# A change to a kernel

A Trainium2 kernel in raw Bass. Each change is traced through the code before it is run; then its result is given, and at the end why.

## The inputs

From the reference program:

~~~python
D_MODEL = 1024
BATCH = 1
SEQ = 1024
DEPTH = 1
GRID_W = 64
CTX_LEN = 256
N_HEADS = 8
N_KV_HEADS = 2
HEAD_DIM = 128
Q_PER_KV = N_HEADS // N_KV_HEADS
ATTN_WIDTH = N_HEADS * HEAD_DIM
KV_WIDTH = N_KV_HEADS * HEAD_DIM
WINDOW = 128
BLOCK = 128
ROPE_THETA = 10000.0
D_RNN = D_MODEL
N_LRU_BLOCKS = 16
LRU_BLOCK = D_RNN // N_LRU_BLOCKS
LRU_C = 8.0
LRU_CONV_W = 4
LRU_CONV_LEFT = 2
N_DIRS = 2
D_FF = 3 * D_MODEL
FFN_CONV_W = 3
N_MOD = 6
EPS = 1e-6
NEG_INF = -1e30
IN_SPLITS = (D_RNN, D_RNN, ATTN_WIDTH, KV_WIDTH, KV_WIDTH, D_MODEL, D_MODEL)
D_IN = sum(IN_SPLITS)
kernel_name = 'hybrid_rglru_swa_convffn_prefix_dit'
_drawn_inputs = setup_inputs
def setup_inputs(seed: int = 0) -> dict:
    key = jax.random.key(seed)
    ks = jax.random.split(key, 32)
    def nrm(k, shape, scale):
        return jax.random.normal(k, shape, jnp.float32) * scale
    u = jax.random.uniform(ks[14], (DEPTH, N_DIRS, D_RNN), jnp.float32, 0.9, 0.999)
    a0 = u ** (1.0 / LRU_C)
    return {
        'x': nrm(ks[0], (BATCH, SEQ, D_MODEL), 1.0),
        'c': nrm(ks[1], (BATCH, D_MODEL), 1.0),
        'ctx': nrm(ks[2], (BATCH, CTX_LEN, D_MODEL), 1.0),
        'c_ctx': nrm(ks[3], (D_MODEL,), 1.0),
        'w_mod': nrm(ks[4], (DEPTH, D_MODEL, N_MOD * D_MODEL), 0.5 * D_MODEL ** -0.5),
        'b_mod': nrm(ks[5], (DEPTH, N_MOD * D_MODEL), 0.02),
        'norm1_w': 1.0 + nrm(ks[6], (DEPTH, D_MODEL), 0.02),
        'w_in': nrm(ks[7], (DEPTH, D_MODEL, D_IN), D_MODEL ** -0.5),
        'lru_conv_w': nrm(ks[8], (DEPTH, LRU_CONV_W, D_RNN), LRU_CONV_W ** -0.5),
        'lru_conv_b': nrm(ks[9], (DEPTH, D_RNN), 0.02),
        'gate_a_w': nrm(ks[10], (DEPTH, N_DIRS, N_LRU_BLOCKS, LRU_BLOCK, LRU_BLOCK), LRU_BLOCK ** -0.5),
        'gate_a_b': nrm(ks[11], (DEPTH, N_DIRS, D_RNN), 0.02),
        'gate_x_w': nrm(ks[12], (DEPTH, N_DIRS, N_LRU_BLOCKS, LRU_BLOCK, LRU_BLOCK), LRU_BLOCK ** -0.5),
        'gate_x_b': nrm(ks[13], (DEPTH, N_DIRS, D_RNN), 0.02),
        'lru_lambda': jnp.log(a0) - jnp.log1p(-a0),
        'sink_logit': nrm(ks[15], (DEPTH, N_HEADS), 0.5),
        'w_o_rnn': nrm(ks[16], (DEPTH, D_RNN, D_MODEL), D_RNN ** -0.5),
        'w_o_attn': nrm(ks[17], (DEPTH, ATTN_WIDTH, D_MODEL), ATTN_WIDTH ** -0.5),
        'w_out': nrm(ks[18], (DEPTH, D_MODEL, D_MODEL), D_MODEL ** -0.5),
        'norm2_w': 1.0 + nrm(ks[19], (DEPTH, D_MODEL), 0.02),
        'w_up': nrm(ks[20], (DEPTH, D_MODEL, 2 * D_FF), D_MODEL ** -0.5),
        'ffn_conv_w': nrm(ks[21], (DEPTH, FFN_CONV_W, 2 * D_FF), FFN_CONV_W ** -0.5),
        'ffn_conv_b': nrm(ks[22], (DEPTH, 2 * D_FF), 0.02),
        'w_down': nrm(ks[23], (DEPTH, D_FF, D_MODEL), D_FF ** -0.5),
        'final_norm_w': 1.0 + nrm(ks[24], (D_MODEL,), 0.02),
    }
def setup_inputs(seed=0):
    import zlib
    import numpy as np
    out = dict(_drawn_inputs(seed))
    spreads = {}
    factors = {'ctx': 2.918,
     'norm1_w': 6.571,
     'gate_a_b': 21.744,
     'gate_x_b': 8.0,
     'sink_logit': 8.0,
     'norm2_w': 8.0,
     'ffn_conv_b': 8.0,
     'final_norm_w': 8.028}
    for name, (base, spread) in spreads.items():
        noise = np.random.default_rng([zlib.crc32(name.encode()), seed]).standard_normal(out[name].shape)
        drawn = base * np.exp(spread * noise) if base else spread * noise
        out[name] = __import__('jax').numpy.asarray(drawn.astype(out[name].dtype))
    for name, factor in factors.items():
        out[name] = (out[name] * factor).astype(out[name].dtype)
    return out
~~~

## The kernel

This version passes the check below. Parts that the changes do not touch are left out, as marked.

~~~python
import numpy as np
import concourse.bass as bass
from concourse import mybir
from contextlib import ExitStack
P = 128
D_MODEL, SEQ, CTX = 1024, 1024, 256
GRID_W, N_HEADS, HEAD_DIM, N_KV = 64, 8, 128, 2
Q_PER_KV = N_HEADS // N_KV
KV_WIDTH = N_KV * HEAD_DIM
D_FF = 3 * D_MODEL
LRU_BLOCK, LRU_C, N_MOD = 64, 8.0, 6
EPS, NEG = 1e-6, -1e30
ROPE_THETA = 10000.0
KC = D_MODEL // P
XT = SEQ // P
TT = XT + CTX // P
ALL = CTX + SEQ
HALF = 512
FC = D_FF // P
GRP = 3
NG = FC // GRP
REST = (N_MOD - 2) * D_MODEL
# ... lines 23 to 28 left out
C_GAB, C_GXB, C_LAM, C_N2, C_FN, C_FCB = 112, 128, 144, 160, 168, 176
C_FCW = 224
N_COL = C_FCW + 3 * 2 * FC
W_RC, W_V, W_K = 0, 8, 10
W_S1, W_S2, W_Q, W_S4, W_S5, W_S6 = 12, 28, 44, 52, 68, 76
A_RC, A_V, A_K = 0, 8, 11
A_S1, A_S2, A_Q, A_S4, A_S5, A_S6 = 15, 31, 47, 55, 71, 79
A_ST2, A_UP0 = 79, 80
PER_G = 2 * GRP + KC
PER_2 = 2 * PER_G
A_ST3 = A_UP0 + NG * PER_G
# ... lines 40 to 54 left out
    before = np.where(k >= q, 0.0, NEG).astype(np.float32)
    after = np.where(k <= q, 0.0, NEG).astype(np.float32)
    return np.stack([before, after], 1)
def build(nc, D, out):
# ... lines 59 to 61 left out
    mult, add, sub = ALU.mult, ALU.add, ALU.subtract
    SCALE = float(HEAD_DIM) ** -0.5
    CONST = 16512
    RING = CONST + 6144
    HX = RING + 6 * 4096
    B = HX + 65536
    at = {}
    def sb(name, off, shape, dt=f32):
        at[name] = (off, off + (2 if dt == bf16 else 4) * int(np.prod(shape[1:])))
        assert at[name][1] <= 229368, name
        return nc.alloc_sbuf_tensor_at(name, shape, dt, offset=off)
# ... lines 73 to 78 left out
    ident = const("ident", [P, P])
    ones = const("ones", [P, P])
    masks = const("masks", [P, 2, P])
    pcol = const("pcol", [P, N_COL])
    silu2 = const("silu2", [P, KC, 2])
    sgm2 = const("sgm2", [P, 2 * KC])
    mod_x = const("mod_x", [P, 2, KC])
# ... lines 86 to 90 left out
    ss = const("ss", [P, TT])
    rms = const("rms", [P, TT])
    rstd0 = const("rstd0", [P, TT])
    sink = const("sink", [P, N_HEADS])
    nsink = const("nsink", [P, N_HEADS])
    epsc = const("epsc", [P, 1])
# ... lines 97 to 108 left out
    hx_hi = sb("hx_hi", HX, [P, KC, SEQ], f32r)
    hx_lo = sb("hx_lo", HX + 32768, [P, KC, SEQ], f32r)
    NXB = 6
# ... lines 112 to 116 left out
    xnT = sb("xnT", B, [P, KC, ALL])
    hc_hi = sb("hc_hi", B + 40960, [P, KC, CTX], f32r)
    hc_lo = sb("hc_lo", B + 49152, [P, KC, CTX], f32r)
    NWM = 4
# ... lines 121 to 129 left out
    racc = sb("racc", B + 57344, [P, REST])
# ... lines 131 to 148 left out
    yq = sb("yq", B, [P, N_HEADS, SEQ])
    khi = sb("khi", B + 32768, [P, N_KV, ALL], f32r)
    klo = sb("klo", B + 43008, [P, N_KV, ALL], f32r)
    vf = sb("vf", B + 53248, [P, TT, KV_WIDTH])
    vc_hi = sb("vc_hi", B + 63488, [P, CTX // P, KV_WIDTH], f32r)
    vc_lo = sb("vc_lo", B + 65536, [P, CTX // P, KV_WIDTH], f32r)
    vl_hi = sb("vl_hi", B + 67584, [P, 3, P], f32r)
    vl_lo = sb("vl_lo", B + 69120, [P, 3, P], f32r)
# ... lines 157 to 164 stand in the diff
    prob = [sb(f"prob{s}", B + 91136 + 10240 * s, [P, Q_PER_KV, NKB * P]) for s in range(2)]
    pt_hi = sb("pt_hi", B + 70656, [P, NKB, HALF], f32r)
    pt_lo = sb("pt_lo", B + 80896, [P, NKB, HALF], f32r)
    xres = [sb(f"xres{s}", B + 98304 + 4096 * s, [P, SEQ]) for s in range(2)]
    sqb = sb("sqb", B + 106496, [P, SEQ])
    ssum = sb("ssum", B + 110592, [P, SEQ])
    rstd = sb("rstd", B + 98304, [P, SEQ])
    nrm = [sb(f"nrm{s}", B + 102400 + 4096 * s, [P, SEQ]) for s in range(2)]
    g_hi = [sb(f"g_hi{p}", HX + 24576 * p, [P, GRP, SEQ], f32r) for p in range(2)]
# ... lines 174 to 182 stand in the diff
    t1_d = nc.dram_tensor("t1_scratch", [KC, P, SEQ], f32).ap()
    ctx = ExitStack()
    with ctx:
        acc = [ctx.enter_context(nc.psum_tensor(f"acc{s}", [P, SEQ], f32)) for s in range(2)]
        gp = ctx.enter_context(nc.psum_tensor("gp", [P, 4 * HALF], f32))
        names = """row_loaded par_loaded par_T par_col c_sig silu_ready lru_e lru_w consts_set sq_done rms_done
        rn_done xn_done raw_T xn_T xT_copied xnT_copied modrow_done modrow_copied modT_done
        modT_read hx_hi_c hx_lo_c hx_hi_x hx_lo_x mt_done mod_ready
        acc_full k_copied k_rope ksv_stored v_copied ctx_conv ctx_centre rest_acc rest_sum rest_ready
        w_hi w_ready g_loaded g_zero g_hi_s g_ready
        xc_centre xc_ready xc_hi xc_lo gate_full gate_read ix_done ex_done th_done sq2_done m_done root_done b_done
        scan_done gelu_done y_done y_hi_s y_lo_s sig_done t1_done q_copied q_swap q_cos q_sin q_rope
# ... lines 195 to 201 stand in the diff
        wr_loaded = [ctx.enter_context(nc.semaphore(f"wr_loaded{s}")) for s in range(2)]
        w_loaded = [ctx.enter_context(nc.semaphore(f"w_loaded{s}")) for s in range(2)]
        xT_stored = [ctx.enter_context(nc.semaphore(f"xT_stored{s}")) for s in range(2)]
        acc_read = [ctx.enter_context(nc.semaphore(f"acc_read{s}")) for s in range(2)]
        k_swap = [ctx.enter_context(nc.semaphore(f"k_swap{s}")) for s in range(2)]
        t1_stored = [ctx.enter_context(nc.semaphore(f"t1_stored{s}")) for s in range(2)]
        t1_loaded = [ctx.enter_context(nc.semaphore(f"t1_loaded{s}")) for s in range(2)]
        xr_loaded = [ctx.enter_context(nc.semaphore(f"xr_loaded{s}")) for s in range(2)]
        out_stored = [ctx.enter_context(nc.semaphore(f"out_stored{s}")) for s in range(2)]
        def wait(eng, sem, value):
# ... lines 212 to 217 stand in the diff
        def slot_read(eng, a0, per=0, i=0):
            w = wait if eng is nc.gpsimd else (lambda e, sem, v: e.wait_ge(sem, v))
            w(eng, acc_read[a0 % 2], a0 // 2 + 1 + per // 2 * i)
# ... lines 221 to 227 left out
        def units(eng, step, finish):
# ... lines 229 to 235 left out
            last = XT - 1
# ... lines 237 to 247 left out
        def _(sp):
# ... lines 249 to 361 left out
            for s in range(2):
                load_w(col(w_in, COL_GB, s), W_S4 + 2 * s)
                load_w(col(w_oa, 0, s), W_S4 + 2 * s + 1)
                if s == 0:
                    sp.wait_ge(S["o_read"], N_KV * XT)
                    for e in range(2):
                        sp.wait_ge(t1_stored[e], 16 * KC // 2)
                load_t1(s, s)
            with sp.Fori(1, KC // 2) as i:
                for s in range(2):
                    load_w(col(w_in, COL_GB + P * s, 2 * i), W_S4 + 2 * s, per=4, i=i)
                    load_w(col(w_oa, P * s, 2 * i), W_S4 + 2 * s + 1, per=4, i=i)
                    wait(sp, S["merged"], 2 * i + s - 1)
                    load_t1(2 * i + s, s)
            def load_xres(m, s):
                sp.dma_start(xres[s][:, :], xT_d[m]).then_inc(xr_loaded[s], 16)
            for m in range(KC):
                load_w(col(w_out, 0, m), W_S5 + m)
                if m == 0:
                    sp.wait_ge(S["merged"], KC)
# ... lines 382 to 391 left out
            def load_down(g, n0, i=0):
                for m in range(KC):
# ... lines 394 to 399 stand in the diff
                    load_down(2 * i + e, W_S6 + 4 * GRP + e * PER_G, i)
            tail = W_S6 + 2 * GRP + PER_2 * (NG // 2 - 1)
            load_up(NG - 1, tail)
# ... lines 403 to 410 stand in the diff
        def _(pool):
            def ones_of(k):
                return ones[:, :].rearrange("p (o n) -> p o n", o=1).to_broadcast([P, k, P])
            def split_w(n0, kc=KC, last_use=None, per=0, i=0):
                s = n0 % 2
                wait(pool, w_loaded[s], 16 * (n0 // 2 + 1) + 16 * (per // 2) * i)
                if last_use is not None:
                    full(pool, last_use, per, i)
                nc.gpsimd.tensor_tensor(whi[s][:, 0:kc, :], wst[s][:, 0:kc, :], ones_of(kc), mult).then_inc(S["w_hi"], 1)
                pool.wait_ge(S["w_hi"], n0 + 1 + per * i)
                nc.gpsimd.tensor_tensor(wlo[s][:, 0:kc, :], wst[s][:, 0:kc, :], whi[s][:, 0:kc, :], sub)\
                    .then_inc(S["w_ready"], 1)
            nc.gpsimd.memset(ones[:, :], 1.0).then_inc(S["consts_set"], 1)
            nc.gpsimd.memset(epsc[:, :], EPS).then_inc(S["consts_set"], 1)
# ... lines 425 to 430 left out
            pool.wait_ge(S["rest_acc"], KC)
# ... lines 432 to 463 left out
            with pool.Fori(0, KC) as i:
                split_w(W_S2 + 2, last_use=A_S2, per=2, i=i)
                split_w(W_S2 + 3, last_use=A_S2 + 1, per=2, i=i)
# ... lines 467 to 474 stand in the diff
            nc.gpsimd.tensor_tensor(vc_lo[:, :, :], vf[:, 0:2, :], vc_hi[:, :, :], sub).then_inc(S["vc_s"], 1)
            def split_queries(n, kh, u):
# ... lines 477 to 483 left out
                nc.gpsimd.tensor_tensor(q_lo[:, :, :], q, q_hi[:, :, :], sub).then_inc(S["q_s"], 1)
            def split_values(n, kh, u):
# ... lines 486 to 493 left out
                nc.gpsimd.tensor_tensor(vl_lo[:, lo:3, :], v, vl_hi[:, lo:3, :], sub).then_inc(S["v_s"], 1)
            def norm_probs(n, kh, u):
                edge = isinstance(n, int) and n in (0, XT - 1)
                wait(pool, S["s_rden"], 2 * u + 2)
# ... lines 498 to 509 stand in the diff
            with pool.Fori(0, KC) as i:
                split_w(W_S4 + 2, last_use=A_S4, per=2, i=i)
                split_w(W_S4 + 3, last_use=A_S4 + 1, per=2, i=i)
            def add_square(m, base):
                pool.wait_ge(S["sqx_done"], base + m + 1)
                if m == 0:
                    nc.gpsimd.tensor_scalar(ssum[:, :], sqb[:, :], 1.0, None, mult).then_inc(S["ssx_done"], 1)
                else:
                    pool.wait_ge(S["ssx_done"], base + m)
                    nc.gpsimd.tensor_tensor(ssum[:, :], ssum[:, :], sqb[:, :], add).then_inc(S["ssx_done"], 1)
# ... lines 520 to 532 left out
            with pool.Fori(0, NG // 2 - 1) as i:
                split_group(2 * GRP, 2 * GRP, KC, i)
                split_group(2 * GRP + PER_G, 2 * GRP, KC, i)
            tail = 2 * GRP + PER_2 * (NG // 2 - 1)
            split_group(tail, 2 * GRP, KC)
            split_group(tail + PER_G, 0, 2)
# ... lines 539 to 545 stand in the diff
            def three(out_ap, w_h, w_l, x_h, x_l, first, last):
                mm(out_ap, w_h, x_h, start=first, stop=False)
                mm(out_ap, w_h, x_l, start=False, stop=False)
                return mm(out_ap, w_l, x_h, start=False, stop=last)
            def weights(n0, per=0, i=0):
                pe.wait_ge(S["w_ready"], n0 + 1 + per * i)
            def slot_free(a0, per=0, i=0):
                slot_read(pe, a0 - 2, per, i)
            def half(a0, n0, h, x_h, x_l, kc=KC, width=HALF, paced=None):
                s = n0 % 2
                o = acc[a0 % 2][:, HALF * h:HALF * h + width]
                for k in range(kc):
                    if paced is not None:
                        pe.wait_ge(S[paced], k + 1)
                    last = three(o, whi[s][:, k, :], wlo[s][:, k, :], x_h[:, k, HALF * h:HALF * h + width],
                                 x_l[:, k, HALF * h:HALF * h + width], k == 0, k == kc - 1)
                return last
            def product(a0, n0, x_h, x_l, kc=KC, per=0, i=0, paced=None):
# ... lines 564 to 566 left out
                half(a0, n0, 1, x_h, x_l, kc).then_inc(S["acc_full"], 1)
# ... lines 568 to 570 left out
            nc.tensor.transpose(acc[0][:, 256:384], prow[2][:, :], ident[:, :]).then_inc(S["par_T"], 1)
            pe.wait_ge(S["par_col"], 4)
            for t in range(TT):
                pe.wait_ge(x_loaded[t % NXB], 16 * (t // NXB + 1))
                if t >= 2:
                    if t >= 3:
                        pe.wait_ge(S["xT_copied"], t - 2)
                    for k in range(KC):
                        last = nc.tensor.transpose(acc[0][:, P * k:P * (k + 1)], xtile[t % NXB][:, P * k:P * (k + 1)],
                                                   ident[:, :])
                    last.then_inc(S["raw_T"], 1)
                if t < KC:
                    pe.wait_ge(wm_loaded[t % NWM], 16 * (t // NWM + 1))
                    pe.wait_ge(S["silu_ready"], 2)
                    for b in range(4):
                        last = mm(gp[0:2, HALF * b:HALF * (b + 1)], silu2[:, t, :], wmod[t % NWM][:, HALF * b:HALF * (b + 1)],
# ... lines 587 to 591 left out
                for k in range(KC):
                    last = nc.tensor.transpose(acc[1][:, P * k:P * (k + 1)], xn[t % 2][:, P * k:P * (k + 1)], ident[:, :])
# ... lines 594 to 596 left out
            for j in range(2 * KC):
                last = nc.tensor.transpose(acc[0][:, 2 * j:2 * j + 2], mrow[0:2, P * j:P * (j + 1)], ident[0:2, 0:2])
            last.then_inc(S["modT_done"], 1)
            pe.wait_ge(S["mod_ready"], 4)
            pe.wait_ge(S["xnT_copied"], TT)
            for n in range(KC):
# ... lines 603 to 605 left out
                half(A_RC + n, W_RC + n, 0, hc_hi, hc_lo, width=CTX, paced="hx_lo_c" if n == 0 else None)\
                    .then_inc(S["acc_full"], 1)
            weights(W_V + 1)
            for t in range(TT):
# ... lines 610 to 612 left out
                if t == 2:
                    pe.wait_ge(S["hx_lo_x"], KC)
                x_h, x_l, c0 = (hc_hi, hc_lo, P * t) if t < 2 else (hx_hi, hx_lo, P * (t - 2))
                o = acc[a % 2][:, KV_WIDTH * (t % 4):KV_WIDTH * (t % 4 + 1)]
                for k in range(KC):
                    last = three(o, x_h[:, k, c0:c0 + P], x_l[:, k, c0:c0 + P], whi2[:, :, k, :], wlo2[:, :, k, :],
                                 k == 0, k == KC - 1)
                if t % 4 == 3 or t == TT - 1:
                    last.then_inc(S["acc_full"], 1)
            for kh in range(N_KV):
# ... lines 623 to 634 stand in the diff
                    pe.wait_ge(S["xc_lo"], c + 1)
                if not (isinstance(c, int) and c == 0 and q == 0):
                    pe.wait_ge(S["gate_read"], 4 * c + q)
                for c0, c1 in ((0, 512), (512, 1024), (1024, ALL)):
                    last = three(gp[:, c0:c1], ghi[:, q, :], glo[:, q, :], xch[:, c0:c1], xcl[:, c0:c1], True, True)
# ... lines 640 to 645 stand in the diff
                    weights(W_S1 + j, 2, i)
                    slot_free(A_S1 + j, 2, i)
                    half(A_S1 + j, W_S1 + j, 0, hx_hi, hx_lo)
                    gate(i - 1, 2 * j)
                    half(A_S1 + j, W_S1 + j, 1, hx_hi, hx_lo).then_inc(S["acc_full"], 1)
# ... lines 651 to 656 left out
            with pe.Fori(1, KC) as i:
                product(A_S2, W_S2, hx_hi, hx_lo, per=2, i=i)
                product(A_S2 + 1, W_S2 + 1, y_hi, y_lo, per=2, i=i)
            with pe.Fori(0, KC // 2) as i:
                product(A_Q, W_Q, hx_hi, hx_lo, per=2, i=i)
                product(A_Q + 1, W_Q + 1, hx_hi, hx_lo, per=2, i=i)
# ... lines 663 to 670 stand in the diff
                pair = gp[:, 1024 * (h % 2):1024 * (h % 2) + 1024]
                if not (isinstance(u, int) and u == 0 and h < 2):
                    pe.wait_ge(S["s_exp"], 4 * u + h - 1)
                if is_edge(n):
                    c0, o0, w = CTX + (0 if n == 0 else P * (n - 1)), 256, 256
# ... lines 676 to 686 left out
                three(pair[:, 512:768], q_hi[:, h, :], q_lo[:, h, :], keys(khi, 0, CTX), keys(klo, 0, CTX), True, True)\
                    .then_inc(S["s_full"], 1)
            def flip(n, kh, u, j):
                nb = 4 if is_edge(n) else 5
                if j >= nb:
# ... lines 692 to 697 stand in the diff
                    pe.wait_ge(S["n_dve"], u + 1)
                if not (isinstance(t, int) and t < 2):
                    pe.wait_ge(S["pt_lo_s"], t - 1)
                kb = j + 1 if is_edge(n) else j
                for h in range(Q_PER_KV):
                    last = nc.tensor.transpose(acc[0][:, HALF * par + P * h:HALF * par + P * (h + 1)],
                                               prob[kh][:, h, P * kb:P * (kb + 1)], ident[:, :])
                last.then_inc(S["pt_full"], 1)
            def weigh(n, kh, u):
# ... lines 707 to 712 left out
                for j in range(nb):
# ... lines 714 to 719 left out
                    last = three(o, v_h, v_l, pt_hi[:, kb, :], pt_lo[:, kb, :], j == 0, j == nb - 1)
                last.then_inc(S["o_full"], 1)
# ... lines 722 to 747 left out
            def statistics(a0, ready):
                slot_free(a0)
                pe.wait_ge(S["ssx_done"], ready)
                for h in range(2):
                    last = mm(acc[a0 % 2][:, HALF * h:HALF * (h + 1)], ones[:, :], ssum[:, HALF * h:HALF * (h + 1)],
                              start=True, stop=True)
                last.then_inc(S["acc_full"], 1)
# ... lines 755 to 758 left out
            def down(j0, p, prods, i=0):
                pe.wait_ge(S["f_lo"], prods)
# ... lines 761 to 763 left out
            with pe.Fori(0, NG // 2 - 1) as i:
                for e in range(2):
                    up(2 * GRP + e * PER_G, i)
                    down(4 * GRP + e * PER_G, e, GRP * (2 * i + e + 1), i)
            tail = 2 * GRP + PER_2 * (NG // 2 - 1)
# ... lines 769 to 783 stand in the diff
                return nc.scalar.activation(o, x, f, **kw)
            act.wait_ge(S["par_col"], 4)
            act_of(sgm2[:, :], pcol[:, 0:2 * KC], ACT.Sigmoid).then_inc(S["c_sig"], 1)
            act.wait_ge(S["lru_e"], 1)
            act_of(lru[:, 1, :], lru[:, 0, :], ACT.Exp, scale=-1.0).then_inc(S["lru_e"], 1)
            act.wait_ge(S["consts_set"], 2)
            def copy_raw(t):
                act.wait_ge(S["raw_T"], t - 1)
                if t >= 4:
                    act.wait_ge(xT_stored[t % 2], 16 * (t // 2 - 1))
                act_of(xTs[t % 2][:, :, :], acc[0][:, :].rearrange("p (k n) -> p k n", k=KC), ACT.Copy).then_inc(S["xT_copied"], 1)
                act.wait_ge(S["xT_copied"], t - 1)
                act.dma_start(xT_d.rearrange("k p n -> p k n")[:, :, P * (t - 2):P * (t - 1)], xTs[t % 2][:, :, :])\
                    .then_inc(xT_stored[t % 2], 16)
            for t in range(TT):
# ... lines 799 to 801 left out
                act_of(squares0[:, :], xtile[t % NXB][:, :], ACT.Square, accum_out=ss[:, t:t + 1]).then_inc(S["sq_done"], 1)
                act.wait_ge(S["sq_done"], t + 1)
                act_of(rms[:, t:t + 1], ss[:, t:t + 1], ACT.Sqrt, scale=1.0 / D_MODEL, bias=epsc[:, 0:1]).then_inc(S["rms_done"], 1)
# ... lines 805 to 808 left out
            act_of(mrow[0:2, :], gp[0:2, :], ACT.Copy).then_inc(S["modrow_copied"], 1)
            def high_w(n0, last_use=None):
# ... lines 811 to 813 left out
                act_of(whi[n0 % 2][:, :, :], wst[n0 % 2][:, :, :], ACT.Copy).then_inc(S["w_hi"], 1)
            high_w(W_RC)
            high_w(W_RC + 1)
            act.wait_ge(S["xnT_copied"], TT)
            act.wait_ge(S["mod_ready"], 4)
# ... lines 819 to 836 stand in the diff
                high_w(n + 2, A_RC + n)
            act.wait_ge(S["hx_lo_x"], KC)
            for j in range(3):
                full(act, A_V + j)
                nt = min(4, TT - 4 * j)
                act_of(vout[:, 4 * j:4 * j + nt, :], acc[(A_V + j) % 2][:, 0:KV_WIDTH * nt].rearrange("p (t n) -> p t n", t=nt),
                       ACT.Copy).then_inc(acc_read[(A_V + j) % 2], 1)
# ... lines 844 to 848 left out
            for kh in range(N_KV):
# ... lines 850 to 852 left out
                act_of(kf[:, :], acc[A_K % 2][:, :], ACT.Copy).then_inc(acc_read[A_K % 2], 1)
# ... lines 854 to 857 left out
                act_of(kout[kh][:, 0:CTX], acc[1 - A_K % 2][:, 0:CTX], ACT.Copy).then_inc(acc_read[1 - A_K % 2], 1)
# ... lines 859 to 877 left out
            def gate_sigmoid(c, q):
# ... lines 879 to 883 left out
                act_of(dst[:, :], gp[:, 0:ALL], ACT.Sigmoid, bias=colat(pcol, base + KC * d, c)).then_inc(S["gate_read"], 1)
            def decays(c):
                if not (isinstance(c, int) and c == 0):
                    act.wait_ge(S["y_done"], 2 * c)
                for d in range(2):
                    act.wait_ge(S["gate_read"], 4 * c + 1 + d)
                    act_of(aa[d][:, :], sr[d][:, :], ACT.Exp, scale=colat(decay[:, 0, :], KC * d, c)).then_inc(S["ex_done"], 1)
                    act.wait_ge(S["ex_done"], 2 * c + d + 1)
                    act_of(sr[d][:, :], sr[d][:, :], ACT.Tanh, scale=colat(decay[:, 1, :], KC * d, c)).then_inc(S["th_done"], 1)
            def roots(c):
                for d in range(2):
                    act.wait_ge(S["m_done"], 2 * c + d + 1)
                    act_of(qq[d][:, :], qq[d][:, :], ACT.Sqrt).then_inc(S["root_done"], 1)
            def gelu(c):
                full(act, A_S1 + 1, 2, c)
                dst = Y[:, c, :] if isinstance(c, int) else Y[:, ds(c, 1), :].rearrange("p o n -> p (o n)")
# ... lines 900 to 907 stand in the diff
                gate_sigmoid(i - 1, 1)
                decays(i - 1)
                gate_sigmoid(i - 1, 2)
                gate_sigmoid(i - 1, 3)
                gelu(i)
# ... lines 913 to 920 left out
            def high(dst, src, sem, c):
                act_of(dst[:, c, :], src[:, c, :], ACT.Copy).then_inc(S[sem], 1)
            def merge_gate(a0, m, s, before):
# ... lines 924 to 926 left out
                act_of(sg[s][:, :], acc[1][:, :], ACT.Sigmoid).then_inc(acc_read[1], 1)
# ... lines 928 to 930 left out
            def store_t1(m, s):
                slot_read(act, A_S2 + 1, 2, m)
                act.dma_start(t1_d[m] if isinstance(m, int) else
                              t1_d.rearrange("k p n -> p k n")[:, ds(m, 1), :].rearrange("p o n -> p (o n)"),
                              t1[s][:, :]).then_inc(t1_stored[s], 16)
# ... lines 936 to 942 left out
            def query_pair(i):
                for s in range(2):
                    full(act, A_Q + s, 2, i)
                    if not (isinstance(i, int) and i == 0 and s == 0):
                        act.wait_ge(S["q_rope"], 2 * i + s)
                    e = (A_Q + s) % 2
                    act_of(qf[:, :], acc[e][:, :], ACT.Copy).then_inc(acc_read[e], 1)
                    slot_read(act, A_Q + s, 2, i)
# ... lines 951 to 967 stand in the diff
                       bias=negm[:, kh, h:h + 1], accum_out=rsum[:, kh, h:h + 1]).then_inc(S["s_exp"], 1)
            def high_block(n, kh, u, j):
# ... lines 970 to 976 left out
                else:
                    act.wait_ge(S["k_lo_s"], 1)
                act_of(pt_hi[:, kb, :], acc[0][:, HALF * par:HALF * (par + 1)], ACT.Copy).then_inc(S["pt_hi_s"], 1)
            def sink_exp(n, kh, u):
                act.wait_ge(S["s_es"], 2 * u + 1)
                act_of(esink[:, kh, :], esink[:, kh, :], ACT.Exp).then_inc(S["s_es"], 1)
            def norm_heads(n, kh, u):
                act.wait_ge(S["s_rden"], 2 * u + 2)
                for h in range(2):
                    pr = prob[kh][:, h, P if is_edge(n) else 0:]
                    act_of(pr, pr, ACT.Identity, scale=rden[:, kh, h:h + 1]).then_inc(S["n_act"], 1)
# ... lines 988 to 1023 left out
            def square(m, a0, base):
                slot_read(act, a0 + m)
                if m or base:
                    act.wait_ge(S["ssx_done"], base + m)
                act_of(sqb[:, :], yq[:, m, :], ACT.Square).then_inc(S["sqx_done"], 1)
# ... lines 1029 to 1038 left out
            def gated(g, j, a0, i=0, after=None):
                p = GRP * g + j
                full(act, a0, PER_2, i)
                if not (isinstance(g, int) and g == 0):
                    act.wait_ge(S["f_lo"], p - GRP + 1)
                act_of(ca[j][:, :], acc[0][:, :], ACT.Identity, scale=fcol(C_FCW + 2 * FC, g, j), bias=fcol(C_FCB, g, j))\
                    .then_inc(S["f_centre"], 1)
                slot_read(act, a0, PER_2, i)
                act_of(ca[j][:, :], ca[j][:, :], ACT.Gelu_apprx_tanh).then_inc(S["f_gelu"], 1)
                full(act, a0 + 1, PER_2, i)
                act_of(cv[j][:, :], acc[1][:, :], ACT.Identity, scale=fcol(C_FCW + 2 * FC + FC, g, j),
                       bias=fcol(C_FCB + FC, g, j)).then_inc(S["f_centre"], 1)
                act.wait_ge(S["f_prod"], p + 1)
                if after is not None:
                    full(act, *after)
                act_of(g_hi[e_of(g)][:, j, :], ca[j][:, :], ACT.Copy).then_inc(S["f_hi"], 1)
# ... lines 1055 to 1057 left out
            def group(g, e, j0, i=0, after=None):
                parity[0] = e
                for j in range(GRP):
                    gated(g, j, A_UP0 + j0 + 2 * j, i, after)
            group(0, 0, 0)
            with act.Fori(0, NG // 2 - 1) as i:
                group(2 * i + 1, 1, 2 * GRP, i, (A_UP0 + 4 * GRP + KC - 1 - PER_G, PER_2, i))
# ... lines 1065 to 1081 stand in the diff
            links = [0]
            def link(ins):
                links[0] += 1
                ins.then_inc(S["dve_link"], 1)
                dve.wait_ge(S["dve_link"], links[0])
# ... lines 1087 to 1092 left out
            v.tensor_copy(pcol[:, 0:112], acc[0][:, 0:112]).then_inc(S["par_col"], 1)
            v.tensor_copy(pcol[:, 352:368], acc[0][:, 112:128]).then_inc(S["par_col"], 1)
            v.tensor_copy(pcol[:, 112:224], acc[0][:, 128:240]).then_inc(S["par_col"], 1)
            v.tensor_copy(pcol[:, 224:352], acc[0][:, 256:384]).then_inc(S["par_col"], 1)
# ... lines 1097 to 1123 left out
            for t in range(TT):
                dve.wait_ge(S["rms_done"], t + 1)
                link(v.reciprocal(rstd0[:, t:t + 1], rms[:, t:t + 1]))
                if t >= 2:
                    dve.wait_ge(S["xn_T"], t - 1)
                v.tensor_scalar(xn[t % 2][:, :], xtile[t % NXB][:, :], rstd0[:, t:t + 1], None, mult).then_inc(S["xn_done"], 1)
# ... lines 1130 to 1134 left out
            for e, dst in ((0, mod_x), (1, mod_c)):
                v.tensor_tensor(dst[:, 1, :], modT[:, 0:KC, e], pcol[:, C_BMOD:C_BMOD + KC], add).then_inc(S["mod_ready"], 1)
# ... lines 1137 to 1141 left out
            def modulated(mods, dst_lo, k, c0, w, hi, hi_sem, lo_sem, last_sem):
                link(v.tensor_scalar(mtmp[k % 2][:, 0:w], xnT[:, k, c0:c0 + w], mods[:, 0, k:k + 1], mods[:, 1, k:k + 1],
                                     mult, add))
                dve.wait_ge(S[hi_sem], k + 1)
                v.tensor_tensor(dst_lo[:, k, :], mtmp[k % 2][:, 0:w], hi[:, k, :], sub).then_inc(S[lo_sem], 1)
# ... lines 1147 to 1154 stand in the diff
                    ins = v.scalar_tensor_tensor(out=dst(off + a, off + b), in0=src[:, a + sh:b + sh], scalar=w_at(j),
                                                 in1=dst(off + a, off + b), op0=mult, op1=add)
                    if j == 3:
                        ins.then_inc(last_sem, 1)
# ... lines 1159 to 1164 stand in the diff
            def add_rest(k):
                dve.wait_ge(wr_loaded[k % 2], 16 * (k // 2 + 1))
                if k == 0:
                    v.tensor_scalar(racc[:, :], wrest[0][:, :], silu2[:, 0, 0:1], None, mult).then_inc(S["rest_acc"], 1)
                else:
                    dve.wait_ge(S["rest_acc"], k)
                    v.scalar_tensor_tensor(out=racc[:, :], in0=wrest[k % 2][:, :], scalar=silu2[:, k, 0:1], in1=racc[:, :],
                                           op0=mult, op1=add).then_inc(S["rest_acc"], 1)
# ... lines 1173 to 1251 left out
            def gated_branch(m, s, i=0):
                slot_read(dve, A_S2 + 2 * s, 4, i)
                full(dve, A_S2 + 2 * s + 1, 4, i)
                if not (isinstance(i, int) and i == 0):
                    dve.wait_ge(t1_stored[s], 16 * i)
                v.tensor_tensor(t1[s][:, :], acc[0][:, :], sg[s][:, :], mult).then_inc(acc_read[0], 1)
# ... lines 1258 to 1262 left out
            def rotate_queries(i):
                for s in range(2):
                    h = 2 * i + s
                    slot_read(dve, A_Q + s, 2, i)
                    yh = chunk(yq, h)
                    v.tensor_tensor(yh, qf[:, :], cosQ[:, :], mult).then_inc(S["q_cos"], 1)
                    dve.wait_ge(S["q_swap"], 64 * h + 64)
                    v.tensor_tensor(qs[:, :], qs[:, :], sinQ[:, :], mult).then_inc(S["q_sin"], 1)
                    dve.wait_ge(S["q_cos"], h + 1)
                    dve.wait_ge(S["q_sin"], h + 1)
                    v.tensor_tensor(yh, yh, qs[:, :], add).then_inc(S["q_rope"], 1)
# ... lines 1274 to 1285 stand in the diff
                lo = 256 if is_edge(n) else 128
                v.reduce_max(smax[:, kh, h:h + 1], pair[:, lo:768], AX.X).then_inc(S["s_max"], 1)
                dve.wait_ge(S["s_max"], 4 * u + h + 1)
                hd = Q_PER_KV * kh + h
                v.tensor_scalar(negm[:, kh, h:h + 1], smax[:, kh, h:h + 1], -SCALE, nsink[:, hd:hd + 1], mult, ALU.min)\
                    .then_inc(S["s_neg"], 1)
            def denominators(n, kh, u):
# ... lines 1293 to 1302 left out
                v.reciprocal(rden[:, kh, :], rden[:, kh, :]).then_inc(S["s_rden"], 1)
# ... lines 1304 to 1370 left out
            def ffn_taps(buf, slot, base, g, j, ct, last):
# ... lines 1372 to 1375 left out
                v.scalar_tensor_tensor(out=buf[:, 0:SEQ - 1], in0=acc[slot][:, 1:SEQ],
                                       scalar=colat(pcol, base + 4 * FC + j, GRP * g),
                                       in1=buf[:, 0:SEQ - 1], op0=mult, op1=add).then_inc(acc_read[slot], 1)
            def group(g, e, j0, i=0):
                for j in range(GRP):
# ... lines 1381 to 1384 left out
                    dve.wait_ge(S["f_gelu"], p + 1)
                    v.tensor_tensor(ca[j][:, :], ca[j][:, :], cv[j][:, :], mult).then_inc(S["f_prod"], 1)
                    dve.wait_ge(S["f_hi"], p + 1)
                    v.tensor_tensor(g_lo[e][:, j, :], ca[j][:, :], g_hi[e][:, j, :], sub).then_inc(S["f_lo"], 1)
            def add_down(j0, i=0):
                for m in range(KC):
# ... lines 1391 to 1394 left out
                    v.scalar_tensor_tensor(out=yq[:, m, :], in0=acc[s][:, :], scalar=rest[:, 3, m:m + 1], in1=yq[:, m, :],
                                           op0=mult, op1=add).then_inc(acc_read[s], 1)
            group(0, 0, 0)
            with dve.Fori(0, NG // 2 - 1) as i:
                for e in range(2):
                    group(2 * i + 1 + e, 1 - e, 2 * GRP + e * PER_G, i)
                    add_down(4 * GRP + e * PER_G, i)
            tail = 2 * GRP + PER_2 * (NG // 2 - 1)
# ... lines 1403 to 1414 stand in the diff
def kernel(**inputs):
    import concourse.bacc as bacc
# ... lines 1417 to 1420 left out
    arrays.update(ident=np.eye(P, dtype=np.float32), masks=window_masks(), rope_cos=cos, rope_sin=sin)
# ... lines 1422 to 1426 left out
~~~

## The check

Each version is built for the chip and then run in the instruction-level simulator with its race detector on. The run must end, and the outputs must be finite and agree with the reference within bounds. A version can fail by a data race, a semaphore race, a deadlock, NaN or inf, wrong values, a read of memory that it has not written, or a refusal by the build. The simulator fills memory that was never written with NaN and refuses most reads of bytes that still belong to an earlier tile.

## Change 1, to the kernel above

~~~diff
--- before.py
+++ after.py
@@ -157,8 +157,8 @@
     kff = sb("kff", B + 70656, [P, N_KV, ALL])
     cosQ = sb("cosQ", B + 80896, [P, SEQ])
     sinQ = sb("sinQ", B + 84992, [P, SEQ])
-    qf = sb("qf", B + 89088, [P, SEQ])
-    qs = sb("qs", B + 93184, [P, SEQ])
+    qf = sb("qf", B + 101376, [P, SEQ])
+    qs = sb("qs", B + 105472, [P, SEQ])
     q_hi = sb("q_hi", B + 111616, [P, Q_PER_KV, P], f32r)
     q_lo = sb("q_lo", B + 113664, [P, Q_PER_KV, P], f32r)
     NKB = 5
@@ -174,9 +174,8 @@
     g_lo = [sb(f"g_lo{p}", HX + 24576 * p + 12288, [P, GRP, SEQ], f32r) for p in range(2)]
     ca = [sb(f"ca{s}", HX + 49152 + 4096 * s, [P, SEQ]) for s in range(GRP)]
     cv = [sb("cv0", HX + 61440, [P, SEQ]), sb("cv1", B + 98304, [P, SEQ]), sb("cv2", B + 102400, [P, SEQ])]
-    rms3 = sb("rms3", HX + 49152, [P, SEQ])
-    rstd3 = sb("rstd3", HX + 53248, [P, SEQ])
-    otile = [sb(f"otile{s}", HX + 4096 * s, [P, D_MODEL]) for s in range(2)]
+    otile = [sb(f"otile{t}", HX + 4096 * t, [P, D_MODEL]) for t in range(XT)]
+    fnrow = sb("fnrow", B + 110592, [P, D_MODEL])
     xT_d = nc.dram_tensor("xT_scratch", [KC, P, SEQ], f32).ap()
     k_d = nc.dram_tensor("k_scratch", [N_KV, P, ALL], f32).ap()
     v_d = nc.dram_tensor("v_scratch", [P, TT, KV_WIDTH], f32).ap()
@@ -195,7 +194,7 @@
         kv_loaded rope_loaded k_hi_s k_lo_s vc_s qv_s s_full s_max s_neg s_exp s_es s_rden n_act n_pool n_dve mask_b
         pt_full pt_hi_s pt_lo_s o_full o_read m_prod m_done4 mg_hi mg_lo x1_done sqx_done ssx_done st_full st_root
         st_rstd n2_a n2_hi n2_tmp n2_lo z_hi_s z_lo_s merged q_s v_s
-        f_centre f_conv f_gelu f_prod f_hi f_lo passed_sp passed_pool x2_done fin_done o_T o_copied dve_link kf_load""".split()
+        f_centre f_conv f_gelu f_prod f_hi f_lo passed_sp passed_pool x2_done fn_loaded o_T o_sq o_rms o_done dve_link kf_load""".split()
         S = {n: ctx.enter_context(nc.semaphore(n)) for n in names}
         x_loaded = [ctx.enter_context(nc.semaphore(f"x_loaded{s}")) for s in range(NXB)]
         wm_loaded = [ctx.enter_context(nc.semaphore(f"wm_loaded{s}")) for s in range(NWM)]
@@ -212,6 +211,8 @@
             eng.wait_ge(sem, value)
             if not isinstance(value, int):
                 eng.sem_inc(S["passed_sp" if eng is nc.sync else "passed_pool"], 1)
+        def o_bank(t):
+            return (gp[:, 0:SEQ], gp[:, SEQ:2 * SEQ], acc[0][:, :], acc[1][:, :])[t % 4]
         def full(eng, a0, per=0, i=0):
             w = wait if eng is nc.gpsimd else (lambda e, sem, v: e.wait_ge(sem, v))
             w(eng, S["acc_full"], a0 + 1 + per * i)
@@ -394,6 +395,9 @@
                     rows = w_dn[:, GRP * g:GRP * (g + 1), :] if isinstance(g, int) else w_dn[:, ds(GRP * g, GRP), :]
                     load_w(rows[:, :, P * m:P * (m + 1)], n0 + m, kc=GRP, per=PER_2, i=i)
             load_up(0, W_S6)
+            sp.wait_ge(S["st_rstd"], 1)
+            sp.dma_start(fnrow[:, :], D["final_norm_w"].rearrange("(o n) -> o n", o=1).to_broadcast([P, D_MODEL]))\
+                .then_inc(S["fn_loaded"], 16)
             with sp.Fori(0, NG // 2 - 1) as i:
                 for e in range(2):
                     load_up(2 * i + 1 + e, W_S6 + 2 * GRP + e * PER_G, i)
@@ -403,8 +407,8 @@
             load_down(NG - 2, tail + 2 * GRP)
             load_down(NG - 1, tail + PER_G)
             for t in range(XT):
-                slot_read(sp, A_ST3 + 1 + t)
-                sp.dma_start(out[0, P * t:P * (t + 1), :], otile[t % 2][:, :]).then_inc(out_stored[t % 2], 16)
+                sp.wait_ge(S["o_done"], t + 1)
+                sp.dma_start(out[0, P * t:P * (t + 1), :], otile[t][:, :]).then_inc(out_stored[t % 2], 16)
             for e in range(2):
                 sp.wait_ge(out_stored[e], 16 * XT // 2)
         @block.gpsimd
@@ -467,8 +471,6 @@
             with pool.Fori(1, KC // 2) as i:
                 split_w(W_Q, last_use=A_Q - 2, per=2, i=i)
                 split_w(W_Q + 1, last_use=A_Q - 1, per=2, i=i)
-            split_w(W_S4, last_use=A_Q + 6)
-            split_w(W_S4 + 1, last_use=A_Q + 7)
             pool.wait_ge(S["kv_loaded"], 16)
             nc.gpsimd.tensor_scalar(vc_hi[:, :, :], vf[:, 0:2, :], 1.0, None, mult).then_inc(S["vc_s"], 1)
             pool.wait_ge(S["vc_s"], 1)
@@ -498,12 +500,16 @@
                 pr = prob[kh][:, 2, P if edge else 0:]
                 nc.gpsimd.tensor_tensor(pr, pr, rden[:, kh, 2:3].to_broadcast([P, pr.shape[-1]]), mult)\
                     .then_inc(S["n_pool"], 1)
-            pool.wait_ge(S["q_rope"], N_HEADS)
             def finish(n, kh, u):
                 norm_probs(n, kh, u)
                 split_values(n, kh, u)
             def step(n, kh, u, before):
+                if isinstance(u, int) and u < N_KV:
+                    pool.wait_ge(S["q_rope"], Q_PER_KV * (u + 1))
                 split_queries(n, kh, u)
+                if isinstance(u, int) and u == 0:
+                    split_w(W_S4, last_use=A_Q + 6)
+                    split_w(W_S4 + 1, last_use=A_Q + 7)
                 if before:
                     finish(*before)
             units(pool, step, finish)
@@ -539,7 +545,6 @@
             for m in range(KC):
                 if m < KC - 2:
                     split_w(W_S6 + tail + PER_G + m + 2, kc=GRP, last_use=A_UP0 + tail + PER_G + m)
-                add_square(m, KC)
         @block.tensor
         def _(pe):
             mm = nc.tensor.matmul
@@ -623,12 +628,6 @@
                 product(A_K + 2 * kh, W_K + kh, hx_hi, hx_lo)
                 slot_free(A_K + 2 * kh + 1)
                 half(A_K + 2 * kh + 1, W_K + kh, 0, hc_hi, hc_lo, width=CTX).then_inc(S["acc_full"], 1)
-            pe.wait_ge(S["rest_acc"], KC)
-            pe.wait_ge(S["modrow_copied"], 1)
-            pe.wait_ge(S["consts_set"], 2)
-            for m in range(4 * KC):
-                last = mm(gp[:, 2 * m:2 * m + 2], racc[:, P * m:P * (m + 1)], ones[:, 0:2], start=True, stop=True)
-            last.then_inc(S["rest_sum"], 1)
             def gate(c, q):
                 if q == 0:
                     pe.wait_ge(S["g_ready"], c + 1)
@@ -640,6 +639,12 @@
                 last.then_inc(S["gate_full"], 1)
             product(A_S1, W_S1, hx_hi, hx_lo)
             product(A_S1 + 1, W_S1 + 1, hx_hi, hx_lo)
+            pe.wait_ge(S["rest_acc"], KC)
+            pe.wait_ge(S["modrow_copied"], 1)
+            pe.wait_ge(S["consts_set"], 2)
+            for m in range(4 * KC):
+                last = mm(gp[:, 2 * m:2 * m + 2], racc[:, P * m:P * (m + 1)], ones[:, 0:2], start=True, stop=True)
+            last.then_inc(S["rest_sum"], 1)
             pe.wait_ge(S["rest_ready"], 1)
             def chunk_step(i, e):
                 for j in range(2):
@@ -663,8 +668,6 @@
             pe.wait_ge(S["mask_b"], 2)
             pe.wait_ge(S["k_lo_s"], 1)
             pe.wait_ge(S["vc_s"], 2)
-            pe.wait_ge(S["q_rope"], N_HEADS)
-            slot_read(pe, A_Q + 7)
             def score(n, kh, u, h):
                 if h == 0:
                     pe.wait_ge(S["q_s"], 2 * u + 2)
@@ -692,6 +695,9 @@
                     return
                 t = block_base(n, u) + j
                 par = (4 * u + j) % 2 if isinstance(u, int) and is_edge(n) and n == 0 else (kh * 5 + j) % 2 if not is_edge(n) else j % 2
+                if j == 0 and isinstance(u, int) and u == 0:
+                    slot_read(pe, A_Q + 6)
+                    slot_read(pe, A_Q + 7)
                 if j == 0:
                     pe.wait_ge(S["n_act"], 2 * u + 2)
                     pe.wait_ge(S["n_pool"], u + 1)
@@ -769,15 +775,17 @@
             up(tail)
             down(tail + 2 * GRP, 0, GRP * (NG - 1))
             down(tail + PER_G, 1, GRP * NG)
-            statistics(A_ST3, 2 * KC)
+            last_down = A_UP0 + tail + PER_G + KC - 1
             for t in range(XT):
-                a = A_ST3 + 1 + t
-                slot_free(a)
-                if t == 0:
-                    pe.wait_ge(S["fin_done"], KC)
+                if t == 2:
+                    slot_read(pe, last_down)
+                if t >= 4:
+                    pe.wait_ge(S["o_done"], t - 3)
                 for k in range(KC):
-                    last = nc.tensor.transpose(acc[a % 2][:, P * k:P * (k + 1)], yq[:, k, P * t:P * (t + 1)], ident[:, :])
-                last.then_inc(S["acc_full"], 1)
+                    if t == 0 and k >= KC - 2:
+                        slot_read(pe, last_down - (KC - 1) + k)
+                    last = nc.tensor.transpose(o_bank(t)[:, P * k:P * (k + 1)], yq[:, k, P * t:P * (t + 1)], ident[:, :])
+                last.then_inc(S["o_T"], 1)
         @block.scalar
         def _(act):
             def act_of(o, x, f, **kw):
@@ -819,18 +827,17 @@
             for k in range(KC):
                 act_of(hc_hi[:, k, :], xnT[:, k, 0:CTX], ACT.Identity, scale=mod_c[:, 0, k:k + 1],
                        bias=mod_c[:, 1, k:k + 1]).then_inc(S["hx_hi_c"], 1)
-            act.wait_ge(S["xn_T"], TT)
-            for s in range(2):
-                act.wait_ge(xT_stored[s], 16 * XT // 2)
-            for k in range(KC):
-                act_of(hx_hi[:, k, :], xnT[:, k, CTX:], ACT.Identity, scale=mod_x[:, 0, k:k + 1],
-                       bias=mod_x[:, 1, k:k + 1]).then_inc(S["hx_hi_x"], 1)
             def lcw(t, c):
                 return pcol[:, C_LCW + KC * t + c:C_LCW + KC * t + c + 1] if isinstance(c, int) else \
                     pcol[:, ds(c + (C_LCW + KC * t), 1)]
             def colat(tile, base, c):
                 return tile[:, base + c:base + c + 1] if isinstance(c, int) else tile[:, ds(c + base, 1)]
+            act.wait_ge(S["xn_T"], TT)
+            for e in range(2):
+                act.wait_ge(xT_stored[e], 16 * XT // 2)
             for n in range(KC):
+                act_of(hx_hi[:, n, :], xnT[:, n, CTX:], ACT.Identity, scale=mod_x[:, 0, n:n + 1],
+                       bias=mod_x[:, 1, n:n + 1]).then_inc(S["hx_hi_x"], 1)
                 full(act, A_RC + n)
                 act_of(xc_ctx[:, n, :], acc[n % 2][:, 0:CTX], ACT.Identity, scale=lcw(2, n),
                        bias=pcol[:, C_LCB + n:C_LCB + n + 1]).then_inc(S["ctx_centre"], 1)
@@ -900,8 +907,8 @@
                 act_of(dst, acc[0][:, :], ACT.Gelu_apprx_tanh).then_inc(acc_read[0], 1)
             centre(0, 0)
             act.wait_ge(S["ksv_stored"], 48)
+            gelu(0)
             act.wait_ge(S["rest_sum"], 1)
-            gelu(0)
             def chunk_step(i, e):
                 gate_sigmoid(i - 1, 0)
                 centre(i, e)
@@ -951,17 +958,20 @@
                     for q in range(4):
                         act.dma_start(qs[32 * q:32 * q + 32, :], qf[32 * (q ^ 1):32 * (q ^ 1) + 32, :])\
                             .then_inc(S["q_swap"], 16)
+            for e in range(2):
+                act.wait_ge(t1_stored[e], 16 * KC // 2)
             query_pair(0)
-            with act.Fori(1, KC // 2) as i:
+            with act.Fori(1, KC // 2 - 1) as i:
                 query_pair(i)
             act.wait_ge(S["kf_load"], 16)
             act_of(khi[:, :, :], kff[:, :, :], ACT.Copy).then_inc(S["k_hi_s"], 1)
+            query_pair(KC // 2 - 1)
             def exp_head(n, kh, u, h):
                 edge = is_edge(n)
                 act.wait_ge(S["s_neg"], 4 * u + h + 1)
                 if not (isinstance(u, int) and u < 2):
                     act.wait_ge(S["o_full"], u - 1)
-                if isinstance(u, int) and u == 0 and h == 0:
+                if isinstance(u, int) and u == 1 and h == 0:
                     act.wait_ge(S["q_rope"], N_HEADS)
                 c0 = 1024 * (h % 2) + (256 if edge else 128)
                 act_of(prob[kh][:, h, P if edge else 0:], gp[:, c0:1024 * (h % 2) + 768], ACT.Exp, scale=SCALE,
@@ -1065,17 +1075,13 @@
                 group(2 * i + 2, 0, 2 * GRP + PER_G, i, (A_UP0 + 4 * GRP + KC - 1, PER_2, i))
             tail = 2 * GRP + PER_2 * (NG // 2 - 1)
             group(NG - 1, 1, tail, 0, (A_UP0 + tail - 1, 0, 0))
-            for m in range(KC):
-                square(m, A_UP0 + tail + PER_G, KC)
-            full(act, A_ST3)
-            act_of(rms3[:, :], acc[A_ST3 % 2][:, :], ACT.Sqrt, scale=1.0 / D_MODEL, bias=epsc[:, 0:1])\
-                .then_inc(acc_read[A_ST3 % 2], 1)
             for t in range(XT):
-                a = A_ST3 + 1 + t
-                full(act, a)
-                if t >= 2:
-                    act.wait_ge(out_stored[t % 2], 16 * (t // 2))
-                act_of(otile[t % 2][:, :], acc[a % 2][:, :], ACT.Copy).then_inc(acc_read[a % 2], 1)
+                act.wait_ge(S["o_T"], t + 1)
+                if t:
+                    act.wait_ge(S["o_sq"], t)
+                act_of(sqb[:, :], o_bank(t), ACT.Square, accum_out=ss[:, t:t + 1]).then_inc(S["o_sq"], 1)
+                act.wait_ge(S["o_sq"], t + 1)
+                act_of(rms[:, t:t + 1], ss[:, t:t + 1], ACT.Sqrt, scale=1.0 / D_MODEL, bias=epsc[:, 0:1]).then_inc(S["o_rms"], 1)
         @block.vector
         def _(dve):
             v = nc.vector
@@ -1147,8 +1153,6 @@
                 dve.wait_ge(S[lo_sem], k + 1)
             for k in range(KC):
                 modulated(mod_c, hc_lo, k, 0, CTX, hc_hi, "hx_hi_c", "hx_lo_c", None)
-            for k in range(KC):
-                modulated(mod_x, hx_lo, k, CTX, SEQ, hx_hi, "hx_hi_x", "hx_lo_x", None)
             def taps(dst, off, src, n, w_at, last_sem, lk):
                 for j, sh in ((0, -2), (1, -1), (3, 1)):
                     a, b = max(0, -sh), n - max(0, sh)
@@ -1159,6 +1163,7 @@
                     else:
                         lk(ins, j)
             for n in range(KC):
+                modulated(mod_x, hx_lo, n, CTX, SEQ, hx_hi, "hx_hi_x", "hx_lo_x", None)
                 dve.wait_ge(S["ctx_centre"], n + 1)
                 taps(lambda a, b: xc_ctx[:, n, a:b], 0, acc[n % 2][:, :], CTX,
                      lambda j: pcol[:, C_LCW + KC * j + n:C_LCW + KC * j + n + 1], acc_read[n % 2], lambda ins, j: link(ins))
@@ -1274,12 +1279,13 @@
             dve.wait_ge(S["rope_loaded"], 64)
             dve.wait_ge(S["y_lo_s"], KC)
             rotate_queries(0)
-            with dve.Fori(1, KC // 2) as i:
+            with dve.Fori(1, KC // 2 - 1) as i:
                 rotate_queries(i)
+            dve.wait_ge(S["k_hi_s"], 1)
+            v.tensor_tensor(klo[:, :, :], kff[:, :, :], khi[:, :, :], sub).then_inc(S["k_lo_s"], 1)
             v.tensor_copy(ident_b[:, :], ident[:, :]).then_inc(S["mask_b"], 1)
             v.tensor_copy(masks_b[:, :, :], masks[:, :, :]).then_inc(S["mask_b"], 1)
-            dve.wait_ge(S["k_hi_s"], 1)
-            v.tensor_tensor(klo[:, :, :], kff[:, :, :], khi[:, :, :], sub).then_inc(S["k_lo_s"], 1)
+            rotate_queries(KC // 2 - 1)
             def maxima(n, kh, u, h):
                 pair = gp[:, 1024 * (h % 2):1024 * (h % 2) + 1024]
                 dve.wait_ge(S["s_full"], 4 * u + h + 1)
@@ -1403,12 +1409,12 @@
             group(NG - 1, 1, tail)
             add_down(tail + 2 * GRP)
             add_down(tail + PER_G)
-            slot_read(dve, A_ST3)
-            v.reciprocal(rstd3[:, :], rms3[:, :]).then_inc(S["st_rstd"], 1)
-            dve.wait_ge(S["st_rstd"], 2)
-            for c in range(KC):
-                v.scalar_tensor_tensor(out=yq[:, c, :], in0=yq[:, c, :], scalar=pcol[:, C_FN + c:C_FN + c + 1], in1=rstd3[:, :],
-                                       op0=mult, op1=mult).then_inc(S["fin_done"], 1)
+            dve.wait_ge(S["fn_loaded"], 16)
+            for t in range(XT):
+                dve.wait_ge(S["o_rms"], t + 1)
+                link(v.reciprocal(rstd0[:, t:t + 1], rms[:, t:t + 1]))
+                v.scalar_tensor_tensor(out=otile[t][:, :], in0=o_bank(t), scalar=rstd0[:, t:t + 1], in1=fnrow[:, :],
+                                       op0=mult, op1=mult).then_inc(S["o_done"], 1)
 _INS = ["x", "c", "ctx", "c_ctx", "w_mod", "b_mod", "norm1_w", "w_in", "lru_conv_w", "lru_conv_b", "gate_a_w", "gate_a_b",
         "gate_x_w", "gate_x_b", "lru_lambda", "sink_logit", "w_o_rnn", "w_o_attn", "w_out", "norm2_w", "w_up", "ffn_conv_w",
         "ffn_conv_b", "w_down", "final_norm_w"]
~~~

### Trace

1. Hunks in order.
 - `qf`, `qs`: B+89088/93184 move to B+101376/105472.
 - `rms3`, `rstd3` go; `otile` becomes eight tiles at HX+4096t; `fnrow` appears at B+110592.
 - Semaphores: `fin_done`, `o_copied` out; `fn_loaded`, `o_sq`, `o_rms`, `o_done` in. `o_bank` rotates four two-bank regions (gp low, gp high, acc[0], acc[1]).
 - SP: `fnrow` DMA after `st_rstd` 1; stores wait on `o_done`.
 - Pool: `split_w(W_S4..)` moves into step u=0; the `q_rope` wait is split; `add_square(m, KC)` goes.
 - PE: `rest_sum` block moves after two S1 products; the `q_rope` and `A_Q+7` waits before scores go, with two `slot_read`s in `flip`; new tail.
 - ACT: hx_hi interleaved with RC; `gelu(0)` before the `rest_sum` wait; `t1_stored` waits; `khi` before the last query pair; exp wait moves to u=1; new tail.
 - DVE: hx_lo interleaved; `klo` before the last rotation; new tail.

2. `qf` is B+101376..105472 and `qs` B+105472..109568. `prob[1]` is B+101376..111616, while `prob[0]` ends at 101376. Does exp overwrite a live `qf`? Unit u=0 writes `prob[0]`, now disjoint. The first `prob[1]` write is u=1, h=0, behind `if isinstance(u, int) and u == 1 and h == 0: act.wait_ge(S["q_rope"], N_HEADS)`. The eighth `q_rope` follows the last `qs` read and the last swap. The overlap is closed.

3. Who held those bytes before `query_pair(0)`? It waits for `acc_full` of A_Q, after every S2 matmul, and MATMULs complete in program order. The `t1` buffers may lie there; their layout is left out, but ACT waits 16·KC/2 = 64 on both `t1_stored`. `sg` is read by the DVE instruction that writes `t1`, so it is covered too.

4. Early `khi`/`klo`: is there a cycle? ACT: pairs 0..2, `kf_load`, `khi`, pair 3. DVE: rotations 0..2, `k_hi_s`, `klo`, `mask_b`, rotation 3. PE finishes all A_Q products before its `k_lo_s` wait; A_Q+7 needs only slot A_Q+5 (pair 2). No edge points backward among the printed lines; the issue of `kf_load` is left out.

5. Removed waits before scores. `split_queries` at u=0 waits `q_rope` 4 (heads 0..3) and at u=1 waits 8; PE's `q_s` 2u+2 carries that on. Scores write gp, not acc. The first acc write is `flip`: `slot_read(pe, A_Q + 6)` is acc_read[1] ≥ 27 (index 53) and A_Q+7 is acc_read[0] ≥ 28 (index 54). Both come at j=0, u=0, ahead of the transpose. `pt_hi` over `kff` keeps its `k_lo_s` wait.

6. Pool at u=0: `q_rope` 4 needs pairs 0 and 1 only, and W_Q+7 is already split. The S4 splits then need `acc_full` of A_Q+6 and A_Q+7, which PE issues before any score. SP loads S4 before its `o_read` wait. This proceeds.

7. hx interleave. ACT n writes hx_hi[n], then waits RC n. PE's RC n needs weights from ACT n-2 and the slot read by DVE n-2. DVE n needs ACT n's two results. Trips 0, 3 and 7 all advance. PE still waits `hx_lo_x` KC at t=2, and the `xn_T` and `xT_stored` waits precede the first hx_hi.

8. `rest_sum` moved. PE still waits `rest_acc`, `modrow_copied` and `consts_set`; product A_S1+1 (index 16) needs slot 14, read by ACT's `kout` copy, not by `gelu(0)`. Question: does anything now overwrite `racc` (B+57344..73728) before those matmuls? `gelu(0)` writes Y[0], and `centre(0, 0)` waits for `acc_full` of A_S1, which formerly implied that `rest_sum` was complete. The offsets of Y and xc are left out. DVE's `dve.wait_ge(S["y_lo_s"], KC)` before writing `yq` at B suggests Y lies at B..B+32768, clear of `racc`; that is only an inference, and xc stays unproved. Gates write gp only after `rest_ready`, so the gate results follow `rest_sum`.

9. `fnrow` ends at B+114688. B = 16512+6144+24576+65536 = 112768, giving 227456, below 229368. It covers exactly `ssum`. `st_rstd` 1 comes after the statistics matmuls have read `ssum`, and the second pass of pool writes has gone. Can SP stall there? `load_up(0)` and the wait need nothing that later loads feed; norm2 uses weights already loaded.

10. Tail indices: GRP=3, NG=8, PER_G=14, PER_2=28; tail = 6+84 = 90; last_down = 80+90+14+7 = 191, one below A_ST3 = 192. Does the t=0 transpose read unfinished `yq`? Chunk k is finished by the reader of index 184+k. The slot rule made down 191 wait for 189 and down 190 for 188, so chunks 0..5 are done. At k=6 PE waits on 190 and at k=7 on 191. Those waits also free acc[0] and acc[1] before t=2 and t=3.

11. Bank reuse: t=4 writes gp low after `o_done` 1, t=7 writes acc[1] after `o_done` 4. DVE's read of bank t follows `o_rms` t+1, hence follows ACT's square. ACT on t+1 is in other banks, so the PSUM collision described by the Trainium skill's PSUM page does not arise. gp's previous users ended in attention.

12. ACT tail: `sqb` reuse waits `o_sq` t; Sqrt waits `o_sq` t+1 before reading `ss`. DVE's reciprocal waits `o_rms`, and `link` puts a semaphore between it and the scalar use, which the Trainium skill's Vector engine page requires. `link` counts statically, so it must not run inside a Fori; printed uses sit in unrolled code. `in0` is the only PSUM tensor input, `in1` is SBUF: legal. `otile` over g_hi/g_lo is written after `o_T`, so after every down matmul.

13. Values: `ss` sums over the 1024 features of one token per partition, then sqrt(ss/1024+eps), reciprocal, times the weight row: the same RMS norm in token layout. `o_done` t+1 gates each store, and no `otile` is reused. Remaining `ssx_done` waits need only the first KC.

14. No printed line leads to a failure. The riskiest new accesses are the last transposes' reads of `yq`, closed by `slot_read(pe, last_down - (KC - 1) + k)`, and S1 writes ahead of `rest_sum`, only partly settled since offsets are unseen. The forecast is a pass, with a data race on `racc` as the main alternative.

Verdict before the run: it passes the check (chance of passing: 76 in 100).

### Result

The version passed the check.

## Why change 1 passed

A near version failed with a data race:

~~~text
RaceCondition: Single-core race (core 0)
WRITE(qs_149) without proper synchronization with prior op READ(t1_0_135) that updates t1_stored0 to 64, but this WRITE only waited on t1_stored0 >= 48. Both are SDMA packets (numbered per (queue, engine) ring, over the whole run, in the order their producers registered them): prior is packets on HWDGE queue of Activation (qActDynamicHW) engines 0,1,2,3,4,5,6,7,8,9,10,11,12,13,14,15 (#25 on engine 0); current is packets on HWDGE queue of Activation (qActDynamicHW) engines 0,1,2,3,4,5,6,7,8,9,10,11,12,13,14,15 (#27 on engine 0): the two DMAs spray these bytes over their engines differently (or  [cut]
[cut]
~~~

From that version to this one:

~~~diff
--- before.py
+++ after.py
@@ -959,4 +959,6 @@
                         act.dma_start(qs[32 * q:32 * q + 32, :], qf[32 * (q ^ 1):32 * (q ^ 1) + 32, :])\
                             .then_inc(S["q_swap"], 16)
+            for e in range(2):
+                act.wait_ge(t1_stored[e], 16 * KC // 2)
             query_pair(0)
             with act.Fori(1, KC // 2 - 1) as i:
~~~

The change moves `qs` to B+105472. The place that could most easily have broken is `query_pair(0)`: its swap DMA, `act.dma_start(qs[32 * q:32 * q + 32, :], ...)`, now writes bytes that the last store of `t1[0]` may still be reading. The layout of `t1` is left out, but the message names the pair and so shows that the two overlap.

Each slot gets KC/2 = 4 stores of 16, so `t1_stored[s]` ends at 64. The near version differs only by lacking the two added lines. There the prior READ(t1_0_135) raises `t1_stored0` to 64, while WRITE(qs_149) was ordered only after 48. That 48 is likely inherited from DVE's `dve.wait_ge(t1_stored[s], 16 * i)` at i = 3, which guards the reuse of `t1` and never the last store.

The added `act.wait_ge(t1_stored[e], 16 * KC // 2)` waits for 64 on both slots before `query_pair(0)`.

Both DMAs are issued from the Activation queue. The deciding rule stands in the Trainium skill's DMA page: nothing orders DMAs across the 16 engines; only the full completion count does. The message agrees, since it says the two spread these bytes over their engines differently.

On a chip. No chip run of this version is shown, and a pass in the simulator leaves that open.

The trace in hindsight. The forecast was right. Step 3 decided it: it asked who held the moved `qf`/`qs` bytes and closed the question with the wait for 64 on both `t1_stored`, the very lines the near version lacks.



Step 3 guessed the overlap ("may lie there"); the message confirms it for `t1[0]` and `qs`. Step 8 rested on left-out offsets of Y and xc and on the left-out body of `centre`; the pass shows no race on `racc` in the simulator. Step 4 left the issue of `kf_load` open; the run ended, so no deadlock came of it. Step 14 ranked the last `yq` transposes and the S1 writes ahead of `rest_sum` as riskiest; neither failed in this run, but the near failure lay at step 3's lines.

To carry over. When a buffer moves onto bytes that an earlier DMA store reads, check that the new writer waits for the last store's full completion count; a reuse wait inside the old loop stops one store short, and a shared issuing queue does not supply the order when the two DMAs spread the bytes over their engines differently.
